# A change to a kernel

A Trainium2 kernel in Tile. Each change is traced through the code before it is run; then its result is given, and at the end why.

## The inputs

From the reference program:

~~~python
D_MODEL = 1024
BATCH = 1
SEQ = 256
DEPTH = 2
DN_HEADS = 4
DN_DK = 128
DN_DV = 128
DN_CONV = 4
DN_CHUNK = 64
DN_WIDTH = DN_HEADS * DN_DV
POOL_WINDOWS = (2, 4, 8, 16)
POOL_GROUP = 128
POOL_WIDTH = POOL_GROUP * len(POOL_WINDOWS)
SA_HEADS = 4
SA_HEAD_DIM = 128
SA_WIDTH = SA_HEADS * SA_HEAD_DIM
IDX_HEADS = 4
IDX_DIM = 64
TOPK_MAX = 256
Q_BLOCK = 128
ROPE_THETA = 10000.0
NORM_EPS = 1e-6
N_BRANCH = 3
BRANCH_WIDTH = 512
SPLIT_SIZES = (DN_WIDTH, DN_WIDTH, DN_WIDTH, DN_WIDTH, DN_HEADS, DN_HEADS,
               POOL_WIDTH, POOL_WIDTH,
               SA_WIDTH, SA_WIDTH, SA_WIDTH, SA_WIDTH, IDX_HEADS * IDX_DIM, IDX_DIM, IDX_HEADS,
               N_BRANCH * D_MODEL)
IN_WIDTH = sum(SPLIT_SIZES)
HEAD_DIM = 64
H_SB = 4
H_FOX = 4
H_MLA = 4
H_DIL = 4
N_HEADS_OUT = H_SB + H_FOX + H_MLA + H_DIL
D_MIX = N_HEADS_OUT * HEAD_DIM
MLA_Q_LORA = 256
MLA_KV_LORA = 128
MLA_NOPE = 64
MLA_ROPE = 32
MLA_V = HEAD_DIM
N_BR = len(DIL_BRANCHES)
N_GROUPS = 4
def setup_inputs(seed=0):
    out = dict(first_inputs(seed))
    for name, value in second_inputs(seed + 1).items():
        if name != "x":
            out[name + "_2"] = value
    return out
def setup_inputs(seed=0):
    import zlib
    import numpy as np
    out = dict(_drawn_inputs(seed))
    spreads = {}
    factors = {'gate_b': 7.077,
     'dn_onorm': 4.514,
     'q_norm': 8.0,
     'k_norm': 8.0,
     'b_forget_2': 8.0,
     'g_cq_2': 8.0,
     'g_ckv_2': 8.0,
     'g_head_2': 5.798,
     'b_group_2': 8.0,
     'b_expert_2': 6.697}
    for name, (base, spread) in spreads.items():
        noise = np.random.default_rng([zlib.crc32(name.encode()), seed]).standard_normal(out[name].shape)
        drawn = base * np.exp(spread * noise) if base else spread * noise
        out[name] = jnp.asarray(drawn.astype(out[name].dtype))
    for name, factor in factors.items():
        out[name] = (out[name] * factor).astype(out[name].dtype)
    return out
~~~

## The kernel

This version passes the check below. Parts that the changes do not touch are left out, as marked.

~~~python
import math
from contextlib import ExitStack, contextmanager
from itertools import chain, cycle
import numpy as np
import concourse.bass as bass
import concourse.tile as tile
from concourse import mybir
F32 = mybir.dt.float32
F32R = mybir.dt.float32r
BF16 = mybir.dt.bfloat16
I32 = mybir.dt.int32
AF = mybir.ActivationFunctionType
OP = mybir.AluOpType
AX = mybir.AxisListType
PSUM = bass.MemoryType.PSUM
T = 256
D = 1024
DEPTH = 2
NEG = -1.0e30
MARK = -3.0e38
SLOTS = 64
NE = 16
ALPHA = (2.0 * DEPTH) ** 0.25
THETA = 10000.0
TOPK = 64
MAGIC = 1597463007.0
AHEAD = 2
ASIDE = ("qc",)
LOG_EXP = "natural_log_exp_and_others"
EXP_TANH = "exp_and_others"
SILU_K = 4
HOLD = 7
HOLD_AT = -1
FULL_A = (1, 5)
LO_G = (1, 3, 5)
WR = 4
WM = 3
WE = 14
WC = 4
RING = 5
OUT_ORDER = (0, 1, 4, 5, 6, 7, 2, 3)
ONE = dict(w4=14, w4s=2, w2=4, w2n=11, w2s=1, w1=14, w1n=13, w1s=3, hi=3, lo=3, j=1)
ONE_P = dict(pd=3, p=2, pn=3)
TWO = dict(w4=15, w4b=8, w2=4, w2a=6, w2b=6, w1=2, w1a=6, w1b=4, wo=4, hi=3, lo=3)
MIX_P = dict(pd=2, p=1, pa=2, pb=3)
MOE_P = dict(p=4, pacc=4)
SLOTS_W = [("w4", 8)] * 15 + [("w4b", 8)] * 8 + [("w2", 4)] * 4 + [("w2b", 4)] * 6 + [("ring", 8)] * RING
SLOTS_1 = [("wo", 8)] * 2 + [("hi", 8), ("lo", 8)] + [("w1", 2)] * 2 + [("w1a", 2)] * 6 + [("w1b", 2)] * 2 + [("w2a", 4)] * 5 + [("x", 8)] * 2
FIRST, SOON = 37, [4, 5, 6, 7]
def _rope(half):
    j = np.arange(half, dtype=np.float32)
    inv = (np.float32(THETA) ** (-(j / np.float32(half)))).astype(np.float32)
    ang = np.arange(T, dtype=np.float32)[:, None] * inv[None, :]
    c, s = np.cos(ang), np.sin(ang)
    lay = lambda a: a.reshape(2, 128, 2 * half).transpose(1, 0, 2).reshape(128, 4 * half)
    return lay(np.concatenate([c, c], 1)), lay(np.concatenate([-s, s], 1))
# ... lines 57 to 114 left out
_FO, _FC, _BO, _BC, _BANDA, _BANDB = _consts()
_PV = {}
_W1 = {}
_W2 = {}
def _lay_t(w):
    k, n = w.shape
    return list(w.reshape(k // 128, 128, n // 128, 128).transpose(2, 1, 0, 3).reshape(n // 128, 128, k))
def _lay_n(w, kk):
    k, n = w.shape
    c = w.reshape(k // 128, 128, n).transpose(1, 0, 2)
    return [c[:, i:i + kk].reshape(128, -1) for i in range(0, k // 128, kk)]
def _pieces(groups, index):
    out = []
    for name, ps in groups:
        index[name] = (len(out), [p.shape[1] for p in ps])
        for p in ps:
            if p.shape[1] < 1024:
                p = np.concatenate([p, np.zeros((128, 1024 - p.shape[1]), p.dtype)], 1)
            out.append(p)
    return np.stack(out)
def _first_pieces(start, n):
    widths = {i0 + j: w for i0, ws in _W1.values() for j, w in enumerate(ws)}
    return [(i, widths[i]) for i in range(start, start + n)]
def arrays(inputs):
    cols = []
    def add(name, a):
        a = np.asarray(a).reshape(-1, 128)
        _PV[name] = (sum(c.shape[0] for c in cols), a.shape[0])
        cols.append(a)
# ... lines 144 to 196 left out
class K:
    def __init__(self, tc, ctx, I, out, stop=None):
        self.tc, self.nc, self.I, self.out, self.stop = tc, tc.nc, I, out, stop
        nc, self.ctx = tc.nc, ctx
        pool = lambda name, bufs, **k: ctx.enter_context(tc.tile_pool(name=name, bufs=bufs, **k))
        self.cp = pool("const", 1)
        self.xp = pool("xp", 1)
        self.ring = pool("ring", RING)
        ld = nc.sync.dma_start
        nc.scalar.preload_act_table_set(LOG_EXP)
        const = lambda name, n, dt=F32: self.cp.tile([128, n], dt, name=name)
        self.x = self.xp.tile([128, 2, D], F32, name="x")
# ... lines 209 to 212 left out
        op = self.first.enter_context(tc.tile_pool(name="onec", bufs=1))
        self.sm = self.first.enter_context(tc.tile_pool(name="small1", bufs=2))
        fc1 = op.tile([128, _FC.shape[1] - nf], F32, name="fc1")
        bc1 = op.tile([128, _BC.shape[1] - nb], BF16, name="bc1")
        pv1, rv1 = op.tile([128, I["pv"].shape[1] - nv], F32, name="pv1"), op.tile([128, DEPTH * 264], F32, name="rv1")
        self.early, self.bufs, self.ahead, self.prepared = [], ONE, 0, {}
# ... lines 219 to 221 left out
        self.warmer = op.tile([128, 512], BF16, name="warmer")
        nc.vector.memset(self.warmer, 0.0)
        for hf in range(2):
# ... lines 225 to 251 left out
    def phase(self, name, bufs):
        with self.tc.tile_pool(name=name, bufs=1, reuse_waits="tile") as self.wp:
            self.bufs = bufs
            yield
    @contextmanager
    def banks(self, name, bufs):
        with self.tc.tile_pool(name=name, bufs=1, space=PSUM, reuse_waits="tile") as self.pp:
            self.pbufs, self.sub = bufs, ""
            yield
    def _t(self, tag, n, name, shape, dt):
        tag = tag + self.sub if tag + self.sub in self.bufs else tag
        t = self.wp.tile([128, n], dt, name=name, tag=tag, bufs=self.bufs[tag])
        if len(shape) < 2:
            return t
        t = t[:, :math.prod(shape)]
        letters = "abcd"[:len(shape)]
        return t.rearrange("p (%s) -> p %s" % (" ".join(letters), " ".join(letters)),
                           **dict(zip(letters[:-1], shape[:-1])))
    def w4(self, name, *shape, dt=F32):
        return self._t("w4", 1024, name, shape, dt)
    def w2(self, name, *shape, dt=F32):
        return self._t("w2", 512, name, shape, dt)
    def w1(self, name, *shape, dt=F32):
        return self._t("w1", 256, name, shape, dt)
    def big(self, name, n, dt=F32):
        ts = [self.w4(name, 4, T, dt=dt) for _ in range((n + 3) // 4)]
        return [ts[i // 4][:, i % 4] for i in range(n)]
    def parts(self, name, n):
        ts = [self.w4(name, 2, 2 * T, dt=F32R) for _ in range((n + 1) // 2)]
        both = [ts[i // 2][:, i % 2] for i in range(n)]
        return [a[:, :T] for a in both], [a[:, T:] for a in both], both
    def s(self, name, *shape, bufs=2, dt=F32):
        return self.sm.tile([128] + list(shape), dt, name=name, bufs=bufs)
    def junk(self, n):
        return self.sm.tile([128, n], BF16, name="junk", tag="junk%d" % n + self.sub, bufs=1)
    def bank(self, tag=None):
        if tag is None:
            tag = "p" + self.sub if "p" + self.sub in self.pbufs else "p"
        return self.pp.tile([128, 512], F32, name=tag, tag=tag, bufs=self.pbufs[tag])
    def dbank(self):
        return self.bank("pd")
    def bank4(self):
        return self.bank().rearrange("p (h n) -> p h n", h=4)
    def mm(self, out, lhsT, rhs, start, stop):
        self.last = self.nc.tensor.matmul(out, lhsT, rhs, start=start, stop=stop, skip_group_check=True)
    def mm3(self, out, lhsT, rhs, start, stop):
        self.mm(out, lhsT[0], rhs[0], start, False)
        self.mm(out, lhsT[0], rhs[1], False, False)
        self.mm(out, lhsT[1], rhs[0], False, stop)
    def warm(self, n, tag=None):
        behind = self.last
        ps = self.bank(tag)[:, :self.warmer.shape[1]]
        for i in range(n):
            self.mm(ps, self.warmer[:, 0:128], self.warmer, True, True)
            if behind is not None:
                self.after(self.last, behind)
    def tr(self, out, in_):
        n = in_.shape[0]
        return self.nc.tensor.transpose(out, in_, self.c["ident"][:n, :n])
    def seed(self, out, in_, first):
        self.nc.tensor.matmul(out, in_, self.c["ident"], start=first, stop=False, is_transpose=True,
                              skip_group_check=True)
    def load(self, src, n=1024):
        t = self.ring.tile([128, 1024], F32, name="w", tag="w")
        self.nc.sync.dma_start(t[:, :n], src)
        return t[:, :n]
    def split(self, a, hi, lo, eng=None):
        r = self.nc.scalar.copy(hi, a)
        (eng or self.nc.vector).tensor_tensor(lo, a, hi.bitcast(F32), op=OP.subtract)
        return r
    def piece(self, src, n, name, eng=None):
        w = self.early.pop(0) if self.early else self.load(src, n)
        hi = self.wp.tile([128, 1024], F32R, name="hi", tag="hi", bufs=self.bufs["hi"])[:, :n]
        lo = self.wp.tile([128, 1024], F32R, name="lo", tag="lo", bufs=self.bufs["hi"])[:, :n]
        r = self.split(w, hi, lo, eng or (self.nc.gpsimd if self.ahead > 0 or name in ASIDE else None))
        self.ahead -= 1
        if self.ahead == HOLD_AT and self.hold is not None:
            self.after(r, self.hold)
            self.hold = None
        return hi, lo
    def group(self, blk, l, name):
        if name in self.prepared:
            yield from self.prepared.pop(name)
            return
        i0, ns = (_W1 if blk == 1 else _W2)[name]
        for j, n in enumerate(ns):
            yield self.piece(self.I["p%d" % blk][l, i0 + j, :, :n], n, name)
    def proj_t(self, blk, l, name, act, use, per=1, into=None):
        kk = len(act[0])
        if into:
            for i, (hi, lo) in enumerate(self.group(blk, l, name)):
                v = [a.rearrange("p (k n) -> p k n", k=kk) for a in (hi, lo)]
                ps = self.dbank()
                for k in range(kk):
                    self.mm(ps, v[0][:, k], act[2][k], k == 0, False)
                    self.mm(ps[:, T:], v[1][:, k], act[0][k], False, k == kk - 1)
                o = into(i)
                self.nc.scalar.copy(o, ps[:, :T])
                self.nc.vector.tensor_tensor(o, o, ps[:, T:], op=OP.add)
                use(i, o)
            return
        i, ps = 0, None
        for hi, lo in self.group(blk, l, name):
            v = [a.rearrange("p (k n) -> p k n", k=kk) for a in (hi, lo)]
            for j in range(per):
                if i % 2 == 0:
# ... lines 358 to 366 left out
    def proj_n(self, blk, l, name, act, n, use, extra=None):
        kk = len(act[0])
        k, g, ps = 0, 0, None
        for hi, lo in self.group(blk, l, name):
            c = hi.shape[1] // n
            v = [a.rearrange("p (k n) -> p k n", k=c) for a in (hi, lo)]
            for j in range(c):
                if k == 0:
# ... lines 375 to 378 left out
                for tb in range(2):
                    ts = slice(tb * 128, tb * 128 + 128)
                    self.mm3(ps[tb], (act[0][k][:, ts], act[1][k][:, ts]), (v[0][:, j], v[1][:, j]),
                             k == 0 and not extra, k == kk - 1)
                k += 1
                if k == kk:
# ... lines 385 to 387 left out
    def rsqrt(self, dst, a):
        V = self.nc.vector
        sh = list(a.shape)
        t = self.sm.tile(sh, F32, name="rsq_t", tag="rsq_t" + self.sub)
        h = self.sm.tile(sh, F32, name="rsq_h", tag="rsq_h" + self.sub)
        V.tensor_scalar(dst.bitcast(I32), a.bitcast(I32), -0.5, MAGIC, op0=OP.mult, op1=OP.add)
        V.tensor_scalar(h, a, -0.5, None, op0=OP.mult)
        for _ in range(3):
            V.tensor_tensor(t, dst, dst, op=OP.mult)
            V.tensor_tensor(t, t, h, op=OP.mult)
            V.scalar_tensor_tensor(dst, t, 1.5, dst, op0=OP.add, op1=OP.mult)
    def power(self, dst, a, scale, eps):
        A = self.nc.scalar
        A.activation(dst, a, AF.Ln, scale=scale, bias=self.c[eps])
        return A.activation(dst, dst, AF.Exp, scale=-0.5)
    def rstd(self, dst, a, scale, eps):
        self.nc.vector.tensor_scalar(a, a, scale, eps, op0=OP.mult, op1=OP.add)
        self.rsqrt(dst, a)
    def softplus(self, dst, src, shape):
        nc = self.nc
        t = self.s("sp", *shape)
        nc.scalar.activation(t, src, AF.Abs)
        nc.scalar.activation(t, t, AF.Exp, scale=-1.0)
        nc.scalar.activation(t, t, AF.Ln, bias=1.0)
        nc.vector.scalar_tensor_tensor(dst, src, 0.0, t, op0=OP.max, op1=OP.add)
    def affine(self, i, dst, ps, scale, bias):
        nc = self.nc
        if i % 2:
            if scale is None:
                nc.vector.tensor_copy(dst, ps)
            elif bias is None:
                nc.vector.tensor_scalar(dst, ps, scale, None, op0=OP.mult)
            else:
                nc.vector.tensor_scalar(dst, ps, scale, bias, op0=OP.mult, op1=OP.add)
        elif scale is None:
            return nc.scalar.copy(dst, ps)
        elif bias is None:
            return nc.scalar.activation(dst, ps, AF.Copy, scale=scale)
        else:
            return nc.scalar.activation(dst, ps, AF.Identity, scale=scale, bias=bias)
    def after(self, a, b):
        self.tc.add_manual_dep(a.ins, b.ins.name, mybir.DependencyInfo(
            mybir.DependencyClass.NoSync, mybir.DependencyReason.DATA), reason="order")
    def preload(self, table, b):
        r = self.nc.scalar.preload_act_table_set(table)
        self.after(r, b)
        return r
    def transposed(self, src, name, scale=None, bias=None, keep=True, banks=(None,)):
        V, A, G = self.nc.vector, self.nc.scalar, self.nc.gpsimd
        full = self.big(name, 8) if keep else [None] * 8
        parts = hi, lo, _ = self.parts(name + "p", 8)
        col = lambda a, c: a[:, c:c + 1]
        for c in range(8):
            ps = self.bank(banks[c % len(banks)])[:, :T]
            for tb in range(2):
                self.tr(ps[:, tb * 128:(tb + 1) * 128], src[tb][:, c * 128:(c + 1) * 128])
            if bias is None:
                if scale is None:
                    A.copy(hi[c], ps)
                else:
                    A.activation(hi[c], ps, AF.Copy, scale=col(scale, c))
                V.scalar_tensor_tensor(lo[c], ps, 1.0 if scale is None else col(scale, c), hi[c].bitcast(F32),
                                       op0=OP.mult, op1=OP.subtract)
            else:
                self.affine(0 if c in FULL_A else 1, full[c], ps, col(scale, c), col(bias, c))
                r = A.activation(hi[c], ps, AF.Identity, scale=col(scale, c), bias=col(bias, c))
                if c == HOLD:
                    self.hold = r
                (G if c in LO_G else V).tensor_tensor(lo[c], full[c], hi[c].bitcast(F32), op=OP.subtract)
        if keep and bias is None:
            for c in range(8):
                G.tensor_tensor(full[c], hi[c].bitcast(F32), lo[c].bitcast(F32), op=OP.add)
        return full, parts
    def rope(self, dst, src, cos, sin, half):
        V = self.nc.vector
        n = src.shape[1]
        bc = lambda a: a[:, None, :].to_broadcast([128, n, a.shape[1]])
        t = self.w2("ropet")[:, :n * 2 * half].rearrange("p (n d) -> p n d", n=n)
        V.tensor_tensor(t[:, :, :half], src[:, :, half:], bc(sin[:, :half]), op=OP.mult)
        V.tensor_tensor(t[:, :, half:], src[:, :, :half], bc(sin[:, half:]), op=OP.mult)
        V.tensor_tensor(dst, src, bc(cos), op=OP.mult)
        return t
    def softmax(self, ps, scale, dst):
        V = self.nc.vector
# ... lines 472 to 483 left out
        for i, p in enumerate(ps):
            w = p.shape[1]
            self.nc.scalar.activation(dst[:, o:o + w], p, AF.Exp, bias=mx[:, 2:3], scale=scale,
                                      accum_out=mx[:, 3 + i:4 + i])
            o += w
# ... lines 489 to 491 left out
        V.tensor_scalar(dst, dst, mx[:, 5:6], None, op0=OP.mult)
    def square(self, tb, hf, vector=False):
        if vector:
            a = self.x[:, tb, hf * 512:(hf + 1) * 512]
            self.nc.vector.scalar_tensor_tensor(self._t("j", 512, "junk", (), BF16), a, 1.0, a, op0=OP.mult, op1=OP.mult,
                                                accum_out=self.squares[:, hf, tb:tb + 1])
            return
        self.nc.scalar.activation(self._t("j", 512, "junk", (), BF16), self.x[:, tb, hf * 512:(hf + 1) * 512], AF.Square,
                                  accum_out=self.squares[:, hf, tb:tb + 1])
    def layer1(self, l):
        nc, I, c, b = self.nc, self.I, self.c, self.b
        V, A = nc.vector, nc.scalar
        x = self.x
        pv = {k[:-1]: v for k, v in self.pv.items() if k.endswith(str(l)) and not k[:-1].endswith("_2")}
        rv = self.rv[l]
        bank, bank4, w1, w2, w4, s = self.bank, self.bank4, self.w1, self.w2, self.w4, self.s
# ... lines 508 to 529 left out
        for hf in range(2):
# ... lines 531 to 537 left out
        _, hT = self.transposed(h, "hT", pv["norm_g"], keep=False, banks=("p", "pn", "pd"))
# ... lines 539 to 560 left out
        def conv(g, i, ps):
            y = z[g][:, i]
            tap = lambda j: cw[:, j * 12 + g * 4 + i:j * 12 + g * 4 + i + 1]
            A.activation(y, ps, AF.Copy, scale=tap(3))
            for j in (2, 1, 0):
                d = 3 - j
                V.scalar_tensor_tensor(y[:, d:], ps[:, :T - d], tap(j), y[:, d:], op0=OP.mult, op1=OP.add)
        def silu2(dst, src, t):
            r = A.activation(t, src, AF.Tanh, scale=0.5)
            V.scalar_tensor_tensor(dst, t, 1.0, src, op0=OP.add, op1=OP.mult)
            return r
# ... lines 572 to 579 left out
        zT = lambda g, h, ch: z[g][:, h, tok(ch)]
        beta, ga, gg, ea, ng = s("beta", 2, 4), s("ga", 2, 4), s("gg", 2, 4), s("ea", 4), s("ng", 2, 4)
        first = A.activation(beta, ba[:, :, 0:4], AF.Tanh, scale=0.5)
        V.tensor_scalar(beta, beta, 0.5, 0.5, op0=OP.mult, op1=OP.add)
# ... lines 584 to 587 left out
        V.tensor_tensor(ng, gg, bc4(ea), op=OP.mult)
        V.tensor_scalar(gg, ng, -1.0, None, op0=OP.mult)
        self.sub = "n"
        ps = bank()
# ... lines 592 to 611 left out
        self.after(A.activation(lk, sk, AF.Ln, bias=c["4e-6"]), table)
# ... lines 613 to 617 left out
        V.tensor_tensor(br, beta, rk, op=OP.mult)
        V.tensor_tensor(tl, tl, rk[:, 0], op=OP.mult)
        V.scalar_tensor_tensor(nkb, eg[:, 1], -1.0, br[:, 1], op0=OP.mult, op1=OP.mult)
        V.tensor_scalar(sv, beta, 0.5, None, op0=OP.mult)
# ... lines 622 to 625 left out
        LT, LQ, AT, TT, TN = [], [], [], [], []
        for ch in range(2):
# ... lines 628 to 639 left out
            L = t4("L")
# ... lines 641 to 665 left out
        ps = bank()
# ... lines 667 to 671 left out
        def pairs(ps, lhsT, rhs):
            for h in range(4):
                for o in (up, down):
                    self.mm(ps[o, h], lhsT[o, h], rhs[o, h], True, True)
# ... lines 676 to 714 left out
        ps = bank4()
# ... lines 716 to 718 left out
        ps = bank4()
# ... lines 720 to 722 left out
        ps = bank4()
# ... lines 724 to 726 left out
        ps = bank4()
# ... lines 728 to 731 left out
        ps = bank4()
# ... lines 733 to 736 left out
        on = [t4("on0"), t4("on1")]
# ... lines 738 to 748 left out
        V.tensor_tensor(rq2, rq, rq, op=OP.mult)
        V.tensor_tensor(so, so, rq2, op=OP.mult)
        self.rstd(ro, so, 1.0 / 128, 1e-6)
        V.tensor_tensor(ro, ro, rq, op=OP.mult)
        V.tensor_scalar(ro, ro, 0.5, None, op0=OP.mult)
# ... lines 754 to 781 left out
        for qb in range(2):
            S = 128 * (qb + 1)
# ... lines 784 to 832 left out
        def gates(n):
            gt[n] = self.big("gt", 8)
            def use(j, ps):
                r = A.activation(gt[n][j], ps, AF.Tanh, scale=0.5, bias=hgb[:, n * 8 + j:n * 8 + j + 1])
                if n == 0 and j == 7:
                    self.preload(LOG_EXP, r)
            pt("g%d" % n, use, into=lambda j: gt[n][j])
        def branch(n, br, last):
            act = ([br[0][:, j] for j in range(4)], [br[1][:, j] for j in range(4)])
            def use(i, ps):
                if n == 1:
                    V.scalar_tensor_tensor(mg[i], gt[n][i], 1.0, ps, op0=OP.add, op1=OP.mult)
                    return
                t = w1("mt")
                V.scalar_tensor_tensor(t, gt[n][i], 1.0, ps, op0=OP.add, op1=OP.mult)
                V.tensor_tensor(mg[i], mg[i], t, op=OP.add)
                if last:
                    self.split(mg[i], mgs[0][i], mgs[1][i])
            self.proj_t(1, l, "b%d" % n, act, use, per=2)
# ... lines 852 to 857 left out
        for qb in range(2):
# ... lines 859 to 863 left out
            mk = self.wp.tile([128, T], BF16, name="mk", tag="mk", bufs=2)
# ... lines 865 to 870 left out
        for h in range(4):
            pT = w2("pT")
            pst = bank()
            for qb in range(2):
                S = 128 * (qb + 1)
# ... lines 876 to 905 left out
        def use(hf, tb, ps):
            cs = slice(hf * 512, (hf + 1) * 512)
            V.scalar_tensor_tensor(x[:, tb, cs], ps, 0.5, x[:, tb, cs], op0=OP.mult, op1=OP.add)
            if l + 1 < DEPTH:
                self.square(tb, hf)
        self.squares = s("ss", 2, 2)
        self.proj_n(1, l, "out", mgs, 512, use)
    def layer2(self, l, xT, xs):
        nc, I, c, b = self.nc, self.I, self.c, self.b
        V, A = nc.vector, nc.scalar
        pv = {k[:-3]: v for k, v in self.pv.items() if k.endswith("_2" + str(l))}
        rv = self.rv[l]
        bank, bank4, w1, w2, w4, s = self.bank, self.bank4, self.w1, self.w2, self.w4, self.s
# ... lines 919 to 944 left out
        def heads(scale, logits, nbr=1, pair=None):
            pts = [w4("pt")[:, :768].rearrange("p (j n) -> p j n", j=2) for _ in range(nbr)]
            for qb in range(2):
                S = 128 * (qb + 1)
# ... lines 949 to 959 left out
        def weigh(g, pts, values):
            parts = []
            for j in range(2):
                lst = []
                for br, p in enumerate(pts[j]):
                    lst.append((values(j, 0, br), p[:, 0:256], 0))
                    lst.append((values(j, 1, br), p[:, 256:384], 128))
                parts.append(lst)
            pv_pair(g, parts)
        def attend(g, scale, values, logits=None, pair=None):
            weigh(g, heads(scale, logits, pair=pair), values)
# ... lines 971 to 1033 left out
        ps = bank()
# ... lines 1035 to 1041 left out
        for tb in range(2):
# ... lines 1043 to 1059 left out
            for src, dst in ((q, mq), (kf, mk)):
                p2 = bank4()
                for h in range(4):
                    self.tr(p2[0:96, h], src[:, h])
                A.copy(dst[0:96, :, tok(tb)], p2[0:96])
        for hp in range(2):
            def logits(j, qb):
                h, ps = 2 * hp + j, bank()[:, :128 * (qb + 1)]
                self.mm(ps, mq[0:96, h, tok(qb)], mk[0:96, h, :128 * (qb + 1)], True, False)
                self.mm(ps[:, tok(qb)], b["identb"], b["causal"], False, True)
                return [ps]
# ... lines 1071 to 1074 left out
        def use_d(i):
            def f(g, tb, ps):
                if i < 3:
                    d, src = w2("droped", 8, 64), w2("dsrc", 8, 64)
                    A.copy(src, ps.rearrange("p (h n) -> p h n", h=8))
                    t = self.rope(d, src, c["ci"][:, tb * 64:tb * 64 + 64],
                                  c["si"][:, tb * 64:tb * 64 + 64], 32)
                    V.tensor_tensor(d, d, t, op=OP.add)
                    p2 = bank4()
                    for j in range(4):
                        self.tr(p2[:, j], d[:, 2 * j:2 * j + 2].rearrange("p a n -> p (a n)"))
                    A.copy(dT[i][:, :, tok(tb)], p2)
                else:
                    o = (i - 3) * 512
                    A.copy(dv[tb][:, o:o + ps.shape[1]], ps)
            return f
        rot = lambda m: dT[m // 4][:, m % 4]
# ... lines 1092 to 1095 left out
        for hp in range(2):
            def pair(qb):
                S = 128 * (qb + 1)
# ... lines 1099 to 1136 left out
            def pair(qb):
                both = [bank()[:, :128 * (qb + 1)] for _ in range(2)]
                for j, ps in enumerate(both):
                    self.mm(ps, fqk[half(j), hp, tok(qb)], fqk[half(j), 2 + hp, :128 * (qb + 1)], True, False)
                for j, ps in enumerate(both):
                    h = 2 * hp + j
                    if qb:
                        self.mm(ps[:, 0:128], lf[:, 0, h:h + 1].to_broadcast([128, 128]), c["stril"], False, False)
                        self.mm(ps[:, 0:128], uf[j][:, tok(1)], c["ones"], False, False)
                    self.mm(ps[:, tok(qb)], uf[j][:, tok(qb)], c["stril"], False, False)
                    self.mm(ps[:, tok(qb)], b["identb"], b["causal"], False, True)
                return [[ps] for ps in both]
# ... lines 1149 to 1154 left out
            def values(j, i, br):
                o = br * 256 + (2 * hp + j) * 64
                return dv[i][:, o:o + 64]
            weigh(6 + hp, pts[hp], values)
        self.sub = ""
        po = [[self.bank(t) for _ in range(2)] for t in ("pd", "pb")]
        for hf in range(2):
            for tb in range(2):
                for k in range(4):
                    self.seed(po[hf][tb][:, tok(k)], xT[hf * 4 + k][:, tok(tb)], k == 0)
        pieces = self.group(2, l, "out")
        x = [self.x[:, 0], self.x[:, 1]]
        zT = [[self._t("w2a", 512, "zT", (4, 128), F32) for _ in range(2)] for _ in range(2)]
        def turn(hf, tb):
            ps = bank("pa").rearrange("p (k n) -> p k n", k=4)
            for k in range(4):
                self.tr(ps[:, k], x[tb][:, tok(hf * 4 + k)])
            (A.copy if hf < tb else V.tensor_copy)(zT[hf][tb], ps)
        pl = bank("p")
        def route(hf, tb):
            for k in range(4):
                self.mm(pl[k * 32:k * 32 + 32, tok(tb)], gw[:, hf * 4 + k], zT[hf][tb][:, k], hf + tb == 0, hf == 1)
        for i in range(0, 8, 2):
            for hf in range(2):
                hi, lo = next(pieces)
                v = [a.rearrange("p (k n) -> p k n", k=2) for a in (hi, lo)]
                f = [act[OUT_ORDER[i + j]] for j in range(2)]
                for tb in range(2):
                    for j in range(2):
                        self.mm3(po[hf][tb], (f[j][0][:, tok(tb)], f[j][1][:, tok(tb)]), (v[0][:, j], v[1][:, j]),
                                 False, i + j == 7)
                    if i == 6:
                        A.copy(x[tb][:, hf * 512:(hf + 1) * 512], po[hf][tb])
                        if hf == 1 and tb == 0:
                            turn(0, 0)
                            turn(0, 1)
# ... lines 1191 to 1198 left out
        for tb in range(2):
# ... lines 1200 to 1203 left out
        for tb in range(2):
            V.scalar_tensor_tensor(sh[:, tb], cs, nm[:, tb:tb + 1], cb, op0=OP.mult, op1=OP.add)
        for tb in range(2):
            V.scalar_tensor_tensor(lg[:, tb], pf[:, tb * 20:tb * 20 + 20], r[:, tb:tb + 1], sh[:, tb],
                                   op0=OP.mult, op1=OP.add)
        A.activation(x[0], x[0], AF.Identity, scale=r[:, 0:1], bias=nm[:, 0:1])
        nc.gpsimd.tensor_scalar(x[1], x[1], r[:, 1:2], nm[:, 1:2], op0=OP.mult, op1=OP.add)
        return lg
    def stats(self, src):
        V = self.nc.vector
        st, mv, r, nm = self.s("bst", 2, 2, 6), self.s("bmv", 2, 2), self.s("brs", 2), self.s("bnm", 2)
        for i in range(2):
            for tb in range(2):
                V.bn_stats(st[:, tb, i], src[i][tb])
        for tb in range(2):
            V.bn_aggr(mv[:, tb], st[:, tb])
        self.power(r, mv[:, :, 1], 1.0, "norm")
        V.scalar_tensor_tensor(nm, mv[:, :, 0], -1.0, r, op0=OP.mult, op1=OP.mult)
        return mv[:, :, 0], r, nm
    def moe(self, l, zh, lg):
        tc, nc, I, c, b = self.tc, self.nc, self.I, self.c, self.b
        V, A_ = nc.vector, nc.scalar
        pv = {k[:-3]: v for k, v in self.pv.items() if k.endswith("_2" + str(l))}
        bank, w1, w2, w4 = self.bank, self.w1, self.w2, self.w4
# ... lines 1228 to 1231 left out
        second = lambda e: [(e + j, 8 + i) for hf in range(2) for i in (hf * 2, hf * 2 + 1) for j in range(2)]
        for e in range(0, NE, 2):
            late = e + 2 == NE
            blocks += first(e) + (second(e - 2) if e and not late else []) + first(e + 1)
        blocks += second(NE - 4) + second(NE - 2)
        slots = chain(SLOTS_W, SLOTS_1, cycle(SLOTS_W))
        def stream():
            at_x = iter(range(2))
            for i in order:
                done = 0
                while done < 8:
                    tag, n = next(slots)
                    if tag == "x":
                        t = self.x[:, next(at_x)]
                    elif tag == "ring":
                        t = self.ring.tile([128, 1024], F32, name="w", tag="w")
                    else:
                        t = self.wp.tile([128, n * 128], F32, name="w", tag=tag, bufs=self.bufs[tag])
                    nc.sync.dma_start(t, I["we"][(l,) + blocks[i]][:, done * 128:(done + n) * 128])
                    have[i] += [(done + j, t[:, j * 128:(j + min(n, 4)) * 128]) for j in range(0, n, 4)]
                    done += n
                yield
        x1t = [self._t("w2a", 512, "x1", (2, T), F32) for _ in range(2)]
        order = [i for i in range(len(blocks)) if i not in SOON]
        order[FIRST:FIRST] = SOON
        have = [[] for _ in blocks]
        todo = stream()
        for _ in range(FIRST + len(SOON)):
            next(todo)
        turns = iter(range(len(blocks)))
        def weights():
            i = next(turns)
            while not have[i]:
                next(todo)
            return [[(o % 4 * 128, t) for o, t in have[i] if o // 4 == k] for k in range(2)]
        part = lambda name, tag, *sh: self._t(tag, 1024, name, sh, F32R)
        zs = [(part("zsh", "hi"), part("zsl", "lo")) for _ in range(2)]
        for tb in range(2):
            last = A_.copy(zs[tb][0], zh[tb])
        self.preload(EXP_TANH, last)
        lo = lambda k, tb, eng: eng.tensor_tensor(zs[tb][1][:, k * 256:k * 256 + 256], zh[tb][:, k * 256:k * 256 + 256],
                                                  zs[tb][0][:, k * 256:k * 256 + 256].bitcast(F32), op=OP.subtract)
        for k in range(3):
            for tb in range(2):
                lo(k, tb, nc.gpsimd)
        pc = bank()
        x1b = [bank("pacc").rearrange("p (k n) -> p k n", k=2) for _ in range(4)]
# ... lines 1279 to 1287 left out
        V.tensor_reduce(gm, g, axis=AX.X, op=OP.max)
        for tb in range(2):
# ... lines 1290 to 1294 left out
        for tb in range(2):
            V.max(out=m8[:, tb], in_=em[:, tb])
        V.memset(m8[:, :, 2:8], MARK)
        for tb in range(2):
            V.match_replace(out=mr[:, tb], in_to_replace=m8[:, tb], in_values=em[:, tb], imm_value=MARK)
        A = self.sm.tile([128, 2, 16], BF16, name="eA", bufs=1)
        V.tensor_scalar(A, mr, MARK, None, op0=OP.is_equal)
# ... lines 1302 to 1305 left out
        self.mm(pc[:, 32:48], b["onesb"], A[:, 1], False, True)
        behind = self.last
        for i, k in turns_[5:]:
            for tb in range(2):
                self.after(self.tr(x1b[i][:, k, tok(tb)], zh[tb][:, tok(i * 2 + k)]), behind)
        self.warm(WC)
        place, pa, cnt = sm("place", 2, 16), sm("pa", 2, 16), sm("cnt", 16)
        V.tensor_tensor(pa, pc[:, 0:32].rearrange("p (b n) -> p b n", b=2), A, op=OP.mult)
        def one_hot(e0):
            Ds = [self._t("w1b", 256, "D", (4, SLOTS), F32R) for _ in range(2)]
            for tb in range(2):
                r = V.tensor_tensor(Ds[tb], c["slot"][:, None, :].to_broadcast([128, 4, SLOTS]),
                                pa[:, tb, e0:e0 + 4, None].to_broadcast([128, 4, SLOTS]), op=OP.is_equal)
            Db = self.sm.tile([128, 2, 4, SLOTS], BF16, name="eDb", bufs=2)
            for tb in range(2):
                nc.gpsimd.tensor_copy(Db[:, tb], Ds[tb].bitcast(F32))
            return Ds, Db, r
        Ds, Db, r = one_hot(0)
        for tb in range(2):
            self.after(lo(3, tb, V), r)
        for _ in range(2):
            next(todo)
        self.sub = "a"
        behind = lambda i: self.after(i, r)
        def gates():
            behind(V.tensor_copy(place, pc[:, 0:32].rearrange("p (b n) -> p b n", b=2)))
            behind(V.tensor_copy(cnt, pc[:, 32:48]))
            gx, gs, g1 = sm("gx", 2, 4), sm("gs", 2), sm("g1", 2)
            G, G2, Gr = sm("G", 2, 16), sm("G2", 2, 16), sm("Gr", 2, 16)
            G3 = self.sm.tile([128, 2, 16, 3], BF16, name="eG3", bufs=1)
            behind(V.tensor_tensor(gx, g, bc(gm, 4), op=OP.subtract))
            self.after(A_.activation(gx, gx, AF.Exp), gathered)
            V.tensor_reduce(gs, gx, axis=AX.X, op=OP.add)
            behind(V.tensor_tensor(G, em, m8[:, :, 0:1].to_broadcast([128, 2, 16]), op=OP.subtract))
            A_.activation(G, G, AF.Exp)
            V.tensor_tensor(G, G, A, op=OP.mult)
            V.tensor_reduce(g1, G, axis=AX.X, op=OP.add)
            V.tensor_tensor(g1, g1, gs, op=OP.mult)
            V.reciprocal(g1, g1)
            V.tensor_tensor(G, G, bc(g1, 16), op=OP.mult)
            V.scalar_tensor_tensor(G2, place, float(SLOTS), G, op0=OP.is_gt, op1=OP.mult)
            V.tensor_scalar(Gr, G, 0.5 / ALPHA, None, op0=OP.mult)
            for i in range(3):
                V.tensor_copy(G3[:, :, :, i], Gr)
                if i < 2:
                    V.tensor_tensor(Gr, Gr, G3[:, :, :, i], op=OP.subtract)
            return G3, G2
        acc = [[None, None], [None, None]]
        def x1_half(hf):
            for i in range(2):
                for k in range(2):
                    j = hf * 4 + i * 2 + k
                    self.affine(k, x1t[i][:, k], x1b[hf * 2 + i][:, k], pv["ln1_g"][:, j:j + 1], pv["ln1_b"][:, j:j + 1])
        def seeds(hf):
            for tb in range(2):
                acc[tb][hf] = bank("pacc")
                for k in range(4):
                    self.seed(acc[tb][hf][:, tok(k)], x1t[k // 2][:, k % 2, tok(tb)], k == 0)
        def gather(ks, Ds, xg):
            for k in ks:
                if k % 2 == 0:
                    both = bank()
                ps = both[:, k % 2 * 256:k % 2 * 256 + 256]
                for tb in range(2):
                    self.mm(ps, zs[tb][0][:, tok(k)], Ds[tb], tb + k % 2 == 0, False)
                    self.mm(ps, zs[tb][1][:, tok(k)], Ds[tb], False, tb == 1)
            done = [self.affine(k, xg[k], both[:, k % 2 * 256:k % 2 * 256 + 256], pv["ln1_g"][:, k:k + 1], pv["ln1_b"][:, k:k + 1])
                    for k in ks]
            return done[0]
        def into_slots(e, after):
            sl = slice(e % 4 * SLOTS, (e % 4 + 1) * SLOTS)
            ps = bank()
            for k in range(8):
                for j, part in enumerate(weights()):
                    for o, w in part:
                        self.mm(ps[j * 64:j * 64 + 64, o:o + w.shape[1]], xg[k][:, sl], w, k == 0, k == 7)
                for f in after.get(k, ()):
                    f()
            a = w2("a")
            A_.copy(a, ps)
            mid.append(a)
        def silu(a):
            ps = bank().rearrange("p (f n) -> p f n", f=4)
            for f in range(4):
                self.tr(ps[:, f], a[:, tok(f)])
            t, h = w1("t", 4, 64), w1("hTe", 4, 64)
            r = A_.activation(t, ps[:, :, 0:64], AF.Tanh, scale=0.5)
            V.scalar_tensor_tensor(t, t, 1.0, ps[:, :, 0:64], op0=OP.add, op1=OP.mult)
            V.tensor_tensor(h, t, ps[:, :, 64:128], op=OP.mult)
            return h, r
        def between(e, Db):
            hs, r = zip(*[silu(mid.pop(0)) for _ in range(2)])
            if e + 2 == NE:
                self.preload(LOG_EXP, r[-1])
            gt = bank()
            gb = gt[:, 0:128].bitcast(BF16)
            pair = lambda tb: Db[:, tb, e % 4:e % 4 + 2].rearrange("p a n -> p (a n)")
            for tb in range(2):
                self.nc.tensor.transpose(gb[:, tok(tb)], pair(tb), b["identb"])
            for tb in range(2):
                self.mm(gt[:, 128:134], pair(tb), G[:, tb, e:e + 2].rearrange("p a n -> p (a n)"), tb == 0, tb == 1)
            gT = w1("gT", dt=F32R)
            V.tensor_copy(gT, gb)
            gs = self.s("gslot", 1)
            for j, o in ((0, slice(0, 64)), (1, slice(64, 128))):
                V.tensor_reduce(gs[o], gt[o, 128 + j * 3:131 + j * 3], axis=AX.X, op=OP.add)
            pairs[e] = (hs, gT, gs, [])
        def out_of_slots(e, hf):
            hs, _, gs, ys = pairs[e]
            ps = bank()
            for f0 in (0, 2):
                wc = [weights() for _ in range(2)]
                for f in range(2):
                    for j in range(2):
                        for o, w in wc[j][f]:
                            self.mm(ps[j * 64:j * 64 + 64, o:o + w.shape[1]], hs[j][:, f0 + f], w, f0 + f == 0, f0 + f == 3)
            yh, yl = w2("yh", dt=F32R), w2("yl", dt=F32R)
            A_.activation(yh, ps, AF.Copy, scale=gs)
            V.scalar_tensor_tensor(yl, ps, gs, yh.bitcast(F32), op0=OP.mult, op1=OP.subtract)
            ys.append((yh, yl))
        def add(e, hfs=(0, 1), behind=True):
            _, gT, _, ys = pairs[e]
            behind = self.last if behind else None
            for hf in hfs:
                yh, yl = ys[hf]
                for tb in range(2):
                    for i, y in enumerate((yh, yl)):
                        self.mm(acc[tb][hf], gT[:, tok(tb)], y, False, i == 1 and e + 2 == NE)
                        if behind is not None:
                            self.after(self.last, behind)
        mid, pairs = [], {}
        xg = self.chunks("xg")
        gather((0, 1), Ds, xg)
        gathered = gather((2, 3), Ds, xg)
        last_Db = Db
        for e in range(0, NE, 2):
            if e == 8:
                self.overflow(l, cnt, G2, zs, pv, acc)
            if e + 2 == NE and l + 1 == DEPTH:
                rows = [self.row("ln2", i) for i in range(2)]
            todo_a, todo_b = {}, {}
            if e == 0:
                todo_a = {0: [lambda: gather((4, 5), Ds, xg)], 2: [lambda: gather((6, 7), Ds, xg)]}
            else:
                todo_a = {1: [lambda: between(e - 2, last_Db)]}
            into_slots(e, todo_a)
            last_Db = Db
            if e == 0:
                G, G2 = gates()
                x1_half(0)
                todo_b = {5: [lambda: seeds(0), lambda: x1_half(1)]}
            elif e == 2:
                todo_b = {2: [lambda: seeds(1), lambda: add(0)]}
            elif e + 2 < NE:
                todo_b = {2: [lambda: add(e - 2)]}
            if e and e + 2 < NE:
                for hf in range(2):
                    out_of_slots(e - 2, hf)
            if e % 4 == 2 and e + 2 < NE:
                next_Ds, next_Db, _ = one_hot(e + 2)
                nxt = self.chunks("xg")
                for at, k in ((3, 0), (3, 2), (6, 4), (6, 6)):
                    todo_b.setdefault(at, []).append(lambda k=k: gather((k, k + 1), next_Ds, nxt))
            if e == 6:
                tc.mark_branch_hint_location(f"spare{l}", hint="LikelyTaken", engines=[mybir.EngineType.PE])
            into_slots(e + 1, todo_b)
            if e % 4 == 2 and e + 2 < NE:
                Ds, Db, xg = next_Ds, next_Db, nxt
        e = NE - 2
        out_of_slots(e - 2, 0)
        between(e, Db)
        out_of_slots(e - 2, 1)
        out_of_slots(e, 0)
        add(e - 2)
        out_of_slots(e, 1)
        add(e, behind=False)
        if l + 1 < DEPTH:
            self.warm(WE)
        mean, r, nm = self.stats([[acc[tb][hf] for tb in range(2)] for hf in range(2)])
        cut = lambda hf: slice(hf * 512, (hf + 1) * 512)
        if l + 1 < DEPTH:
            for hf in range(2):
                V.tensor_scalar(zh[0][:, cut(hf)], acc[0][hf], r[:, 0:1], nm[:, 0:1], op0=OP.mult, op1=OP.add)
                A_.activation(zh[1][:, cut(hf)], acc[1][hf], AF.Identity, scale=r[:, 1:2], bias=nm[:, 1:2])
            return
        out = self.out.rearrange("(b p) d -> p b d", p=128)
        def centred(hf, tb):
            return V.scalar_tensor_tensor(zh[tb][:, cut(hf)], acc[tb][hf], mean[:, tb:tb + 1], rows[0][:, cut(hf)],
                                          op0=OP.subtract, op1=OP.mult)
        before = [centred(hf, 0) for hf in range(2)][-1]
        for hf in range(2):
            o = zh[0][:, cut(hf)]
            A_.activation(o, o, AF.Copy, scale=r[:, 0:1])
            nc.gpsimd.tensor_tensor(o, o, rows[1][:, cut(hf)], op=OP.add)
            o = zh[1][:, cut(hf)]
            self.after(centred(hf, 1), before)
            before = V.scalar_tensor_tensor(o, o, r[:, 1:2], rows[1][:, cut(hf)], op0=OP.mult, op1=OP.add)
            for tb in (1, 0):
                nc.sync.dma_start(out[:, tb, cut(hf)], zh[tb][:, cut(hf)])
    def row(self, name, i):
        t = self._t("hi", 1024, "row", (), F32)
        a = self.I[name]
        self.nc.sync.dma_start(t, bass.AP(tensor=a.tensor, offset=a.offset + i * D, ap=[[0, 128], [1, D]]))
        return t
    def overflow(self, l, cnt, G2, zs, pv, sums):
        tc, nc, I = self.tc, self.nc, self.I
        V = nc.vector
        mx = self.sm.tile([128, 1], F32, name="mxc", bufs=1)
        mi = self.sm.tile([128, 1], I32, name="mxi", bufs=1)
        V.tensor_reduce(mx, cnt, axis=AX.X, op=OP.max)
# ... lines 1516 to 1520 left out
        g = self.sm.tile([128, 2, 1], F32, name="ovg", bufs=1)
# ... lines 1522 to 1525 left out
        ps = self.bank().rearrange("p (a n) -> p a n", a=2)
        x1 = [self._t(tag, 1024, "x1", (4, T), F32) for tag in ("hi", "lo")]
        x1 = [x1[k // 4][:, k % 4] for k in range(8)]
        with tc.If(n > SLOTS, label=f"spare{l}"):
            for k in range(8):
# ... lines 1531 to 1533 left out
                self.affine(k, x1[k], ps[:, k % 2], pv["ln1_g"][:, k:k + 1], pv["ln1_b"][:, k:k + 1])
            with tc.For_i(0, NE, 1) as e:
                V.tensor_copy(g, G2[:, :, bass.ds(e, 1)])
                for f in range(4):
# ... lines 1538 to 1556 left out
    def run(self):
# ... lines 1558 to 1567 left out
        self.sm = self.ctx.enter_context(tc.tile_pool(name="small", bufs=2))
# ... lines 1569 to 1571 left out
        with self.phase("two", TWO):
            for l in range(DEPTH):
# ... lines 1574 to 1579 left out
                with self.banks(f"moe{l}", MOE_P):
# ... lines 1581 to 1583 left out
                    aff = (pv["ln2_g"], pv["ln2_b"])
                    if self.stop == ("b", l) and l + 1 < DEPTH:
                        return self.untranspose(self.chan([[t] for t in tok], self.chunks("xT"), *aff), fin)
    def chunks(self, name):
        ts = [self._t("wo", 1024, name, (4, T), F32) for _ in range(2)]
        return [ts[i // 4][:, i % 4] for i in range(8)]
    def chan(self, src, dst, scale, bias):
        for c in range(8):
            ps = self.bank()[:, :T]
            for tb in range(2):
                for i, a in enumerate(src[tb]):
                    self.seed(ps[:, tb * 128:(tb + 1) * 128], a[:, c * 128:(c + 1) * 128], i + tb == 0)
            self.affine(c, dst[c], ps, scale[:, c:c + 1], bias[:, c:c + 1])
        return dst
    def untranspose(self, xT, fin):
        y = [self.w4("y0"), self.w4("y1")]
        for tb in range(2):
            for hf in range(2):
                ps = self.bank()
                for k in range(4):
                    self.tr(ps[:, k * 128:(k + 1) * 128], xT[hf * 4 + k][:, tb * 128:(tb + 1) * 128])
                (self.nc.scalar.copy if hf else self.nc.vector.tensor_copy)(y[tb][:, hf * 512:(hf + 1) * 512], ps)
        fin(y)
def kernel(**inputs):
# ... lines 1608 to 1612 left out
    for name, a in host.items():
        aps[name] = nc.dram_tensor("in_" + name, a.shape, mybir.dt.from_np(a.dtype), kind="ExternalInput").ap()
    out = nc.dram_tensor("out_0", (1, T, D), F32, kind="ExternalOutput").ap()
# ... lines 1616 to 1620 left out
~~~

## The check

Each version is built for the chip and then run in the instruction-level simulator with its race detector on. The run must end, and the outputs must be finite and agree with the reference within bounds. A version can fail by a data race, a semaphore race, a deadlock, NaN or inf, wrong values, a read of memory that it has not written, or a refusal by the build. The simulator fills memory that was never written with NaN and refuses most reads of bytes that still belong to an earlier tile. Tile gives a tile its slot at its first write; tiles of one tag take their slots in the order in which the code first writes them, while other ready work may be reordered; a deadlock over slots is found when the kernel is built.

## Change 1, to the kernel above

~~~diff
--- before.py
+++ after.py
@@ -414,11 +414,11 @@
         nc = self.nc
         if i % 2:
             if scale is None:
-                nc.vector.tensor_copy(dst, ps)
+                return nc.vector.tensor_copy(dst, ps)
             elif bias is None:
-                nc.vector.tensor_scalar(dst, ps, scale, None, op0=OP.mult)
+                return nc.vector.tensor_scalar(dst, ps, scale, None, op0=OP.mult)
             else:
-                nc.vector.tensor_scalar(dst, ps, scale, bias, op0=OP.mult, op1=OP.add)
+                return nc.vector.tensor_scalar(dst, ps, scale, bias, op0=OP.mult, op1=OP.add)
         elif scale is None:
             return nc.scalar.copy(dst, ps)
         elif bias is None:
@@ -1169,7 +1169,7 @@
             ps = bank("pa").rearrange("p (k n) -> p k n", k=4)
             for k in range(4):
                 self.tr(ps[:, k], x[tb][:, tok(hf * 4 + k)])
-            (A.copy if hf < tb else V.tensor_copy)(zT[hf][tb], ps)
+            (A.copy if tb else V.tensor_copy)(zT[hf][tb], ps)
         pl = bank("p")
         def route(hf, tb):
             for k in range(4):
@@ -1321,12 +1321,8 @@
                 nc.gpsimd.tensor_copy(Db[:, tb], Ds[tb].bitcast(F32))
             return Ds, Db, r
         Ds, Db, r = one_hot(0)
-        for tb in range(2):
-            self.after(lo(3, tb, V), r)
-        for _ in range(2):
-            next(todo)
         self.sub = "a"
-        behind = lambda i: self.after(i, r)
+        behind = lambda i: self.after(i, gathered[1])
         def gates():
             behind(V.tensor_copy(place, pc[:, 0:32].rearrange("p (b n) -> p b n", b=2)))
             behind(V.tensor_copy(cnt, pc[:, 32:48]))
@@ -1334,10 +1330,10 @@
             G, G2, Gr = sm("G", 2, 16), sm("G2", 2, 16), sm("Gr", 2, 16)
             G3 = self.sm.tile([128, 2, 16, 3], BF16, name="eG3", bufs=1)
             behind(V.tensor_tensor(gx, g, bc(gm, 4), op=OP.subtract))
-            self.after(A_.activation(gx, gx, AF.Exp), gathered)
+            self.after(A_.activation(gx, gx, AF.Exp), gathered[0])
             V.tensor_reduce(gs, gx, axis=AX.X, op=OP.add)
             behind(V.tensor_tensor(G, em, m8[:, :, 0:1].to_broadcast([128, 2, 16]), op=OP.subtract))
-            A_.activation(G, G, AF.Exp)
+            self.after(A_.activation(G, G, AF.Exp), gathered[0])
             V.tensor_tensor(G, G, A, op=OP.mult)
             V.tensor_reduce(g1, G, axis=AX.X, op=OP.add)
             V.tensor_tensor(g1, g1, gs, op=OP.mult)
@@ -1371,7 +1367,7 @@
                     self.mm(ps, zs[tb][1][:, tok(k)], Ds[tb], False, tb == 1)
             done = [self.affine(k, xg[k], both[:, k % 2 * 256:k % 2 * 256 + 256], pv["ln1_g"][:, k:k + 1], pv["ln1_b"][:, k:k + 1])
                     for k in ks]
-            return done[0]
+            return done
         def into_slots(e, after):
             sl = slice(e % 4 * SLOTS, (e % 4 + 1) * SLOTS)
             ps = bank()
@@ -1435,8 +1431,12 @@
                             self.after(self.last, behind)
         mid, pairs = [], {}
         xg = self.chunks("xg")
-        gather((0, 1), Ds, xg)
+        begun = gather((0, 1), Ds, xg)
+        for tb in range(2):
+            self.after(lo(3, tb, V), begun[1])
         gathered = gather((2, 3), Ds, xg)
+        for _ in range(2):
+            next(todo)
         last_Db = Db
         for e in range(0, NE, 2):
             if e == 8:
@@ -1447,7 +1447,7 @@
             if e == 0:
                 todo_a = {0: [lambda: gather((4, 5), Ds, xg)], 2: [lambda: gather((6, 7), Ds, xg)]}
             else:
-                todo_a = {1: [lambda: between(e - 2, last_Db)]}
+                todo_a = {1: [lambda: between(e - 2, last_Db)] + [lambda: add(e - 4)] * (e > 4 and e != 8)}
             into_slots(e, todo_a)
             last_Db = Db
             if e == 0:
@@ -1456,8 +1456,8 @@
                 todo_b = {5: [lambda: seeds(0), lambda: x1_half(1)]}
             elif e == 2:
                 todo_b = {2: [lambda: seeds(1), lambda: add(0)]}
-            elif e + 2 < NE:
-                todo_b = {2: [lambda: add(e - 2)]}
+            elif e == 6:
+                todo_b = {2: [lambda: add(4)]}
             if e and e + 2 < NE:
                 for hf in range(2):
                     out_of_slots(e - 2, hf)
~~~

### Trace

1. The diff, in order.
- `affine`: the three VectorE branches now return their instruction. No buffer changes.
- `turn`: the engine that copies a "pa" bank to `zT[hf][tb]` (tag w2a) becomes `A.copy if tb`.
- After `one_hot(0)`: `lo(3, tb, V)` and two `next(todo)` leave. `behind` orders after `gathered[1]`, not `r`.
- `gates`: both Exp activations are ordered after `gathered[0]`.
- `gather` returns the whole list.
- `lo(3, ...)` comes after the first gather, ordered behind `begun[1]`. The two `next(todo)` come after the second gather.
- `todo_a` gains `add(e - 4)` for e > 4, e != 8. `todo_b` keeps an `add` only at e == 2 and e == 6. Tags w2a (yh, yl), w1a (gT) and the `acc` banks are touched.

2. Do the returned objects exist and sit on the right engine? `affine(k, ...)` receives scale and bias. For k = 1 and 3 it runs the new `return nc.vector.tensor_scalar(...)`; for k = 0 and 2 it returns the ScalarE Identity. So `begun[1]` and `gathered[1]` are VectorE and `gathered[0]` is ScalarE. `lo(3, tb, V)`, the place and cnt copies, and both subtractions are VectorE; both Exps are ScalarE. Every NoSync edge joins two instructions of one engine and points to an earlier one, so none closes a cycle of such edges and data dependencies alone; the slots are counted below. `behind` names `gathered` late: it is called inside `gates()` at e = 0, after `gathered = gather((2, 3), Ds, xg)`.

3. `turn`. For (hf, tb) = (1, 1) the copy moves from VectorE to ScalarE; the other three pairs keep their engine. The Trainium skill's PSUM page lets ScalarE read PSUM, and the destination is fp32 in SBUF. The calls for hf = 1 are left out, but the matmul in `route` reads the same `zT` tile that this copy writes, a dependency Tile records whichever engine is used.

4. Does any gather read the low part before `lo(3)` writes it? `lo(k)` covers columns 256k to 256k+255, so k = 3 covers 768 to 1023, that is `tok(6)` and `tok(7)`. `gather((0,1))` and `gather((2,3))` read columns 0 to 511, covered by `lo` 0 and 1. The first reader of 768 onward is `gather((6, 7), Ds, xg)` at k = 2 of `into_slots(0)`, written after the moved `lo`.

5. Where do the moved stream blocks land? SLOTS_W has 120+64+16+24+40 = 264 units, 33 blocks. Of SLOTS_1, the wo, hi and lo entries give 4 blocks, and w1, w1a, w1b plus three w2a give 32 units, 4 blocks: 41, matching FIRST + len(SOON). The two moved calls therefore take two w2a tiles and then `self.x[:, 0]`.
   - w2a: between the old and new place, `chunks("xg")` (wo), gather banks and, by the moved `lo(3, tb, V)`, the low parts are written, and no w2a tile. Tag order is unchanged.
   - `self.sub = "a"` is now set before them, but `stream` calls `self.wp.tile` with its tag directly, so the suffix does not apply.
   - `self.x[:, 0]`: if this is `zh[0]` (the call is left out in `run`), its transposes, copies and `lo` are all written before the DMA, `lo(3)` still among them. The overwrite is ordered by Tile's write-after-read tracking.

6. Is every pair added once, after its `ys`? e = 2: add(0). e = 4: none. e = 6: add(2) in `todo_a`, add(4) in `todo_b`. e = 8: none. e = 10, 12, 14: add(6), add(8), add(10). Tail: add(12), add(14). All eight are present. `out_of_slots(2)` runs at e = 4, before add(2) at e = 6; `out_of_slots(10)` runs at e = 12, before add(10). The lambdas run within their own trip, so `e` holds the intended value, and a list times False is empty.

7. Do later adds run w2a (6 buffers) out of slots? `w2` with sub "a" takes that tag.
   - The streamed pair from step 5 belongs to block 41, that is expert 4, k = 1 (first(4) begins at 40 if `first` gives 8). It lives up to e = 4, as before.
   - e = 4: `between(2)` frees a2 and a3; a4, then four ys(2) make 5. a5 makes 6 with add(2) still pending: exactly full, no wait needed.
   - e = 6: `between(4)` at k = 1 frees a4 and a5, add(2) frees four. a6 and ys(4) make 5; add(4) frees four in `into_slots(7)`; then a7.
   - e = 8: a6 and a7 are freed by `between(6)`; a8, ys(6), a9 make 6. e = 10 frees a8 and a9, then ys(6). e = 12 repeats this.
   - e = 14: `between(12)` and add(10) empty it; a14, a15, ys(12,0) make 4; `between(14)` leaves 2; then 4, 6, and add(12) frees four before the last two.
   Nothing needs a seventh slot whose release lies behind it in a cycle. Even when ys(4) waits for ys(2), add(2) is earlier PE work that depends on none of ys(4).

8. Does gT run w1a (6 buffers) out? One `between` writes t, h, t, h, gT, five tiles. At e = 6 only gT(2) is still live: the two h of pair 2 were consumed by `out_of_slots(2)`. 1 + 5 = 6 even before the t tiles die. e = 10, 12 and 14 are the same. At the tail, `between(14)` meets h, h and gT of pair 12: with t, h, t that is 6, and the second h takes the first t's slot, gT the second's. add(10) has already freed gT(10).
   `gslot`, with 2 buffers, is last read in `out_of_slots`, so later adds do not extend it.

9. PSUM. Tag p has 4 banks. pc now lives until copies ordered after `gathered[1]`, but its copies were already written after `into_slots(0)`. Together with one gather bank, the expert's ps and a second gather bank that is 4; gather banks are freed by their own affines, which do not need pc to be freed. No ring of waits. The `acc` banks are started by `seeds`, and every add uses start False; the PSUM page says such a matmul adds where the bit is set, which the seeds did for those columns. The stop flag still falls at e + 2 == NE in add(14).

10. Is the state at `overflow` altered? Its body is partly left out. At e = 8, adds 0, 2 and 4 are written and a6, a7 live, as in the old schedule; add(6) follows it in both. The If block therefore meets the same live tiles and sums.

11. Weighing. No fault was found. The riskiest new access is yh, yl and gT of a pair held across the next expert; it fits exactly at 6 of 6. The moved DMA into `self.x[:, 0]` stays after `lo(3, tb, V)`. The forecast is a pass, with a small reserve for unseen lines and exact slot fills.

Verdict before the run: it passes the check (chance of passing: 88 in 100).

### Result

The version passed the check. It also gave the right result on a Trainium2 chip.

## Why change 1 passed

A near version deadlocked:

~~~text
DeadlockException: Deadlock detected!
Tile eDb_10674 (needed by I-10675, InstTensorCopy from kernel.py::1321) is waiting for a slot of tag 'eDb' (without tag= or offset=, a tile's tag is its name) of pool 'small' (bufs=2); all of that tag's slots are held by eDb_10086, eDb_9728.
Tile ow_10191 (needed by I-10201, BassTileConditionalBlock from kernel.py::1529) is waiting for a slot of tag 'w2a' of pool 'two' (bufs=6); all of that tag's slots are held by a_10038, a_10177, yh_10057, yh_10078, yl_10058, yl_10079.
[cut]
~~~

From that version to this one:

~~~diff
--- before.py
+++ after.py
@@ -1322,6 +1322,4 @@
             return Ds, Db, r
         Ds, Db, r = one_hot(0)
-        for _ in range(2):
-            next(todo)
         self.sub = "a"
         behind = lambda i: self.after(i, gathered[1])
@@ -1438,4 +1436,6 @@
             self.after(lo(3, tb, V), begun[1])
         gathered = gather((2, 3), Ds, xg)
+        for _ in range(2):
+            next(todo)
         last_Db = Db
         for e in range(0, NE, 2):
@@ -1448,5 +1448,5 @@
                 todo_a = {0: [lambda: gather((4, 5), Ds, xg)], 2: [lambda: gather((6, 7), Ds, xg)]}
             else:
-                todo_a = {1: [lambda: between(e - 2, last_Db)] + [lambda: add(e - 4)] * (e > 2)}
+                todo_a = {1: [lambda: between(e - 2, last_Db)] + [lambda: add(e - 4)] * (e > 4 and e != 8)}
             into_slots(e, todo_a)
             last_Db = Db
~~~

The place most likely to break was `overflow` at e = 8. Its conditional block needs a w2a slot for the tile the message names `ow`, whose allocation line is left out. TWO gives w2a six slots.

In this version `add(4)` stands in `todo_b` at e == 6, and `(e > 4 and e != 8)` adds nothing at e = 8. So before the block the four yh/yl tiles of pair 4 are finished; of the a and y tiles only a6 and a7 remain, leaving four slots.

The near version kept that `add(4)` but its `(e > 2)` also called `add(4)` at e = 8, inside `into_slots(8)`, written after `overflow`. The yh/yl tiles of pair 4 then had a reader behind the block. The message lists six holders of w2a: two a, two yh, two yl, by order a6, a7 and pair 4's (likely). The block waits for them and they wait for work behind the block.

The `eDb` wait is likely downstream: its holders fit `one_hot(4)` and `one_hot(8)`, and the first is last read by `between(6)`, also behind the block.

The rule, from code and message: a tile for which the conditional block needs a slot must not wait for a release that itself waits for the block or for work behind it.

The trace in hindsight. Step 10 decided it: at e = 8 adds 0, 2 and 4 are written and only a6 and a7 live, as in the old schedule; step 6 supports it with one add per pair. Step 7 leaves e = 2 out: there the pair of block 41, the two x1t tiles, a2 and four y tiles ask for 9 of 6, resolved by waits, as releases can run first. Step 11 ranks the 6-of-6 fit first, while the narrow point was the block. Step 10 rested on the partly left-out `overflow`, step 5 on a guess that zh is `self.x`. If so, the near version's earlier `next(todo)` would also let a weight DMA precede `lo(3, tb, V)` (not run). The result settles the slot fits.

To carry over. When accumulations are deferred across loop trips, list which tiles still have a reader written after a conditional block, and check that the block's own tiles of that tag find free slots without them.
